# A change to a kernel

A Trainium2 kernel in raw Bass. Each change is traced through the code before it is run; then its result is given, and at the end why.

## The inputs

From the reference program:

~~~python
D_MODEL = 1024
BATCH = 1
SEQ = 512
DEPTH = 1
GRID_W = 64
CTX_LEN = 256
N_Q_HEADS = 8
N_KV_HEADS = 2
HEAD_DIM = 64
GROUP = N_Q_HEADS // N_KV_HEADS
ATTN_DIM = N_Q_HEADS * HEAD_DIM
KV_DIM = N_KV_HEADS * HEAD_DIM
CONV_DIM = D_MODEL - ATTN_DIM
MIX_DIM = ATTN_DIM + CONV_DIM
CONV_K = 3
OFF_K = ATTN_DIM
OFF_V = OFF_K + KV_DIM
OFF_B = OFF_V + KV_DIM
OFF_C = OFF_B + CONV_DIM
OFF_U = OFF_C + CONV_DIM
MIX_IN_DIM = OFF_U + CONV_DIM
D_FF = 2816
N_MOD = 9
ROPE_THETA = 10000.0
Q_BLOCK = 128
ATTN_SCALE = HEAD_DIM ** -0.5
EPS = 1e-6
D_MIX = D_MODEL
RET_HEADS = 4
RET_WIDTH = D_MIX // 2
RET_DK = RET_WIDTH // RET_HEADS
RET_DV = RET_WIDTH // RET_HEADS
GLA_HEADS = 4
GLA_WIDTH = D_MIX - RET_WIDTH
GLA_DV = GLA_WIDTH // GLA_HEADS
GLA_DK = GLA_DV // 2
GLA_RANK = 16
GLA_GATE_NORM = 16.0
CHUNK = 64
ROPE_BASE = 10000.0
N_KEYS = 128
N_EXPERTS = N_KEYS * N_KEYS
PEER_HEADS = 8
PEER_TOPK = 16
PEER_DQ = 256
PEER_BLOCK = 128
N_MOD_2 = 6
IN_COLS = sum(IN_SIZES)
def setup_inputs(seed=0):
    out = dict(first_inputs(seed))
    for name, value in second_inputs(seed + 1).items():
        if name != "x":
            out[name + "_2"] = value
    return out
def setup_inputs(seed=0):
    import zlib
    import numpy as np
    out = dict(_drawn_inputs(seed))
    spreads = {}
    factors = {'norm_ffn1': 4.836,
     'q_norm': 8.0,
     'k_norm': 8.0,
     'attn_out_norm': 3.888,
     'conv_out_norm': 3.896,
     'norm_ffn2': 5.283,
     'norm1_w_2': 5.11,
     'norm2_w_2': 4.561,
     'gla_gk_bias_f_2': 7.121,
     'gla_gk_bias_b_2': 7.716,
     'norm_f_w_2': 2.837}
    for name, (base, spread) in spreads.items():
        noise = np.random.default_rng([zlib.crc32(name.encode()), seed]).standard_normal(out[name].shape)
        drawn = base * np.exp(spread * noise) if base else spread * noise
        out[name] = __import__('jax').numpy.asarray(drawn.astype(out[name].dtype))
    for name, factor in factors.items():
        out[name] = (out[name] * factor).astype(out[name].dtype)
    return out
~~~

## The kernel

This version passes the check below. Parts that the changes do not touch are left out, as marked.

~~~python
from contextlib import ExitStack
import concourse.bass as bass
import numpy as np
from concourse import mybir
F32 = mybir.dt.float32
F32R = mybir.dt.float32r
U32 = mybir.dt.uint32
I32 = mybir.dt.int32
ALU = mybir.AluOpType
ACT = mybir.ActivationFunctionType
AX_X = mybir.AxisListType.X
ds = bass.ds
P = 128
D = 1024
KD = D // P
T = 512
C = 256
TC = T + C
HALF = TC // 2
FF = 2816
FT = FF // P
EPS = 1e-6
W_RING = 4
TILE = KD * P
SLOT = 4096
FIRST_MODS = 2 * KD
ADA_TILES = 9 * KD
MOD_TILES = 6 * KD
MOD_COLS = 4 * P
ADA_GROUPS, MOD_GROUPS = ADA_TILES * P // MOD_COLS, MOD_TILES * P // MOD_COLS
# ... lines 31 to 39 stand in the diff
RET_SCALE = 128 ** -0.5
GLA_SCALE = 64 ** -0.5
CHUNK = 64
NCH = T // CHUNK
GATE_NORM = 16.0
PEER_H, PEER_K, N_KEYS = 8, 16, 128
# ... lines 46 to 48 left out
BATCH = 4
SEARCH_PARTS = 14
CREDIT = 2
UNIT = {}
# ... lines 53 to 59 left out
    UNIT[_name] = _at
    _at += _n
BY_FEATURE, BY_TOKEN = (0, 1, 3, 5), (2, 4, 6, 7)
TILE_OF, TILE_END = {}, []
# ... lines 64 to 76 left out
TILE_FREE = [0] * W_RING + TILE_END[:-W_RING]
# ... lines 78 to 92 left out
N_ROWS = _at
N_BIAS = ADA_TILES + MOD_TILES
CONST = {}
# ... lines 96 to 102 stand in the diff
N_DX, N_DC = 896, 640
N_DIST = T + N_DC
N_VEC_DMAS = 26
# ... lines 106 to 109 left out
def constants():
    t = np.zeros((P, N_CONST), np.float32)
    def put(name, value):
        at, n = CONST[name]
        t[:, at:at + n] = value
# ... lines 115 to 118 left out
    pairs, halves = np.zeros((P, P)), np.zeros((P, P))
# ... lines 120 to 126 left out
    put("causal_f", same & (p[:, None] <= p[None, :]))
    put("causal_b", same & (p[:, None] >= p[None, :]))
    reset = np.ones(TC)
    reset[0:T:CHUNK], reset[T] = 0.0, 0.0
# ... lines 131 to 136 stand in the diff
        put(f"mean{n}", 1.0 / n)
    tok, rope = np.arange(T), []
    for name, dim, place in (("pairs", HD, (p % 64) // 2), ("halves", 128, p % 64)):
# ... lines 140 to 163 left out
def build(nc, a, out):
    with ExitStack() as ctx:
# ... lines 166 to 172 left out
        def sem(name):
            return ctx.enter_context(nc.semaphore(name))
        acc = pb("acc", [P, 4, 512])
        mod_ps = pb("mod_ps", [P, 512])
        sums = pb("sums", [P, 2, 512])
        misc = pb("misc", [P, 512])
# ... lines 179 to 182 left out
        modw, modw_parts = sb_split("modw", 2 * TILE)
        arena, arena_parts = sb_split("arena", 17148)
        vec = sb("vec", 256)
        cond = sb("cond", 32)
        mods = sb("mods", 2 * N_BIAS)
        gains = sb("gains", 5 * 16)
        halfg = sb("halfg", 2 * 16)
        squares, squares_parts = sb_split("squares", 2 * TC)
        rstd, rstd_parts = sb_split("rstd", TC)
        tmp, tmp_parts = sb_split("tmp", TC)
# ... lines 193 to 197 left out
        modrows, modrows_parts = sb_split("modrows", MOD_COLS)
        def c_(name, parts=P):
            at, n = CONST[name]
            return cst[0:parts, at:at + n]
# ... lines 202 to 204 left out
        ident, ones = c_("ident"), c_("ones")
        x_ = resid[:, :].rearrange("p (j t) -> p j t", j=KD)
        lo768 = hid[:, KD * TC:].rearrange("p (j t) -> p j t", j=KD)
        lo512 = hid[:, KD * TC:KD * TC + KD * T].rearrange("p (j t) -> p j t", j=KD)
        Wlo = wring[:, 0:SLOT].rearrange("p (s k n) -> p s k n", s=W_RING, k=KD)
        hi768r, lo768r = (hid_parts[:, KD * TC * i:KD * TC * (i + 1)].rearrange("p (j t) -> p j t", j=KD) for i in range(2))
# ... lines 211 to 217 stand in the diff
        hgate = halfg[:, :].rearrange("p (n k c) -> p n k c", n=2, k=KD)
        sq = squares[:, :].rearrange("p (s t) -> p s t", s=2)
        def ar(at, *shape):
            n = int(np.prod(shape))
# ... lines 222 to 239 left out
        lo_ff768, lo_ff512 = (arena_parts[:, 0:FT * t].rearrange("p (f t) -> p f t", f=FT) for t in (TC, T))
        hi_ff768 = ([(tmp_parts[:, 0:HALF], tmp_parts[:, HALF:TC]), (rstd_parts[:, 0:HALF], rstd_parts[:, HALF:TC])]
# ... lines 242 to 244 left out
        hi_ff512 = [(hid_parts[:, T * f:T * (f + 1)],) for f in range(FT)]
        sg = squares[:, 0:1024].rearrange("p (s t) -> p s t", s=2)
# ... lines 247 to 267 left out
        pair = ([wring[:, 2 * D * i:2 * D * (i + 1)] for i in range(4)] + [arena[:, 4096 + 2 * D * i:4096 + 2 * D * (i + 1)] for i in range(2)]
# ... lines 269 to 291 left out
        tok_loaded, tok2_loaded = sem("tok_loaded"), sem("tok2_loaded")
        const_loaded, vec_loaded = sem("const_loaded"), sem("vec_loaded")
        dist_loaded, keys_loaded = sem("dist_loaded"), sem("keys_loaded")
        w_loaded = [sem(f"w_loaded{i}") for i in range(W_RING)]
# ... lines 296 to 302 stand in the diff
        acc_free = [sem(f"acc_free{i}") for i in range(2)]
        rows_zeroed, vec_turned, vec_ready, cond_ready = sem("rows_zeroed"), sem("vec_turned"), sem("vec_ready"), sem("cond_ready")
        sq_ready, sq_used, rstd_ready = sem("sq_ready"), sem("sq_used"), sem("rstd_ready")
        h_scaled, h_ready, x1_ready = sem("h_scaled"), sem("h_ready"), sem("x1_ready")
        silu_ready = sem("silu_ready")
        dve_step, act_step = sem("dve_step"), sem("act_step")
        normed = sem("normed")
        copied = sem("copied")
        negmax_ready, exp_ready, prob_ready = sem("negmax_ready"), sem("exp_ready"), sem("prob_ready")
        probT_ready, probT_act, probT_dve = sem("probT_ready"), sem("probT_act"), sem("probT_dve")
        o_ready, o_copied = sem("o_ready"), sem("o_copied")
        mods_ready, conv_ready = sem("mods_ready"), sem("conv_ready")
        pairs_loaded, halves_loaded = sem("pairs_loaded"), sem("halves_loaded")
        decay_abs, decay_exp, la_ready, ln_ready = sem("decay_abs"), sem("decay_exp"), sem("la_ready"), sem("ln_ready")
        dist_arg, dist_exp, dist_done = sem("dist_arg"), sem("dist_exp"), sem("dist_done")
        gla_arg, gla_exp, gla_kd, gla_qk = sem("gla_arg"), sem("gla_exp"), sem("gla_kd"), sem("gla_qk")
        gla_states, gla_o = sem("gla_states"), sem("gla_o")
        rowsrc_ready, tile_read = sem("rowsrc_ready"), sem("tile_read")
        pair_loaded = [sem(f"pair_loaded{i}") for i in range(N_PAIRS)]
        idx_ready = sem("idx_ready")
        top_ready, p_exp_ready, topk_step = sem("top_ready"), sem("p_exp_ready"), sem("topk_step")
        dots_done, gelu_ready, weights_ready = sem("dots_done"), sem("gelu_ready"), sem("weights_ready")
        diag_ready, up_used = sem("diag_ready"), sem("up_used")
# ... lines 326 to 331 left out
        def pairs(eng, steps, body, first=0):
# ... lines 333 to 343 left out
        def _(pe):
# ... lines 345 to 366 left out
            def stat(tiles, t, weights):
                for j in range(tiles):
                    stat_tile(j, tiles, t, weights)
            def mod_half(o, weights, blk, half):
                for j in range(4):
                    mm = nc.tensor.matmul(o[32 * j:32 * j + 2, :], cnd[:, blk, 4 * half + j, :], weights[:, j, :],
                                          start=(half == 0), stop=(half == 1), skip_group_check=True)
                mm.then_inc(mod_half_done, 1)
            def mod_turn(group):
                pe.wait_ge(modrows_ready, group + 1)
# ... lines 377 to 392 stand in the diff
                nc.tensor.matmul(o, wh, low, start=False, stop=False)
                return nc.tensor.matmul(o, wl, high, start=False, stop=last)
            def to_features(u, src):
# ... lines 396 to 399 left out
                mm.then_inc(acc_ready, 1)
# ... lines 401 to 406 left out
            nc.tensor.transpose(misc[:, 128:128 + N_BIAS], rows2[0:N_BIAS, :],
                                ident[0:N_BIAS, 0:N_BIAS]).then_inc(vec_turned, 1)
# ... lines 409 to 413 left out
                nc.tensor.matmul(bank, c_("zero"), cst[:, 0:512], start=True, stop=True)
            for group in range(FIRST_GROUPS):
                for half in range(2):
                    pe.wait_ge(first_loaded[2 * group + half], 16)
                    mod_half(acc[:, group, :], Mfirst[2 * group + half], 0, half)
# ... lines 419 to 429 stand in the diff
                        b = 2 * (u0 % 2)
                        pe.wait_ge(acc_free[u0 % 2], i * halves + (u0 // 2 + 1))
                        for m in range(2):
                            s = s0 + 2 * sub + m
                            if hf == 0:
                                pe.wait_ge(w_ready, i * 4 + (s + 1))
                            for k in range(KD):
                                if isinstance(i, int) and q == 0 and m == 0:
                                    pe.wait_ge(h_ready, h_before + k + 1)
# ... lines 439 to 454 stand in the diff
                    for c, (first, stop) in enumerate(CHUNKS):
                        s = TILE_OF[name] + 3 * j + c
                        pe.wait_ge(w_ready, s + 1)
                        for f in range(first, stop):
                            if j == 0:
                                pe.wait_ge(ff_ready, ff_before + f + 1)
                            for hf in range(len(high[f])):
                                mm = split_product(acc[:, b + hf, 0:width], s % W_RING, f - first, P, high[f][hf],
# ... lines 463 to 475 stand in the diff
                pe.wait_ge(w_ready, s + 1)
                for hf in range(halves):
                    for i, k in enumerate(order):
                        if arriving and hf == 0:
# ... lines 480 to 482 left out
                mm.then_inc(acc_ready, 1)
            def to_tokens(u, features):
# ... lines 485 to 487 left out
                mm.then_inc(acc_ready, 1)
# ... lines 489 to 557 left out
            stat(4, T, c_("mean512"))
            for t in range(KD):
                feature_tile(UNIT["mix_out"] + t, TILE_OF["mix_out"] + t, mix_hir, mixTr,
# ... lines 561 to 575 stand in the diff
            stat(KD, TC, c_("mean1024"))
            s = TILE_OF["proj"]
            def both(name, s):
# ... lines 579 to 636 left out
            for d in range(2):
                base = UNIT[f"gla{d}"]
# ... lines 639 to 665 left out
                def gla_out(h):
                    emptied(pe, base + 5 + h)
                    for r in range(4):
                        nc.tensor.matmul(banks[h][:, r * P:(r + 1) * P], gv[:, r, h * P:(h + 1) * P],
                                         gP[:, h % 2, r * P:(r + 1) * P], start=(d == 0 and r == 0), stop=False,
                                         skip_group_check=True)
# ... lines 672 to 746 left out
        def _(act):
# ... lines 748 to 752 left out
            def run(o, i, func, **kw):
                return nc.scalar.activation(o, i, func, **kw)
# ... lines 755 to 759 left out
            def halves(o):
                return o.rearrange("p (a t) -> p a t", a=2)
            def stat(tiles, t, source, used=0, meanwhile=(), only=None):
                for j in range(tiles):
                    x1 = source(j)
                    if n.sq >= 2:
                        act.wait_ge(sq_used, n.sq - 1 if only is None else n.sq)
                    run(sq[:, n.sq % 2 if only is None else only, 0:t], x1, ACT.Square).then_inc(sq_ready, 1)
                    n.sq += 1
                for s in meanwhile:
                    high_part(s)
                act.wait_ge(sq_used, n.sq)
                o, mean = (logs[:, 0:T], sums[:, 0, :]) if t == T else (halves(logs[:, :]), sums[:, :, 0:HALF])
                link(run(o, mean, ACT.Ln, bias=c_("eps")))
                if used:
                    act.wait_ge(normed, used)
                run(rstd[:, 0:t], logs[:, 0:t], ACT.Exp, scale=-0.5).then_inc(rstd_ready, 1)
            def shift(norm, high, low, tile, t, stage):
                act.wait_ge(mods_ready, stage)
# ... lines 779 to 784 left out
            def high_part(s, turn=0):
                act.wait_ge(w_loaded[s % W_RING], turn * 16 + (s // W_RING + 1) * 16)
                cols, blocks = 32 if s == TILE_OF["w_out"] - 1 else P, 6 if isinstance(turn, int) and s + turn * W_RING in SHORT_TILES else KD
                run(Whir[:, s % W_RING, 0:blocks, 0:cols], Wlo[:, s % W_RING, 0:blocks, 0:cols], ACT.Copy).then_inc(w_high, 1)
            def ahead(s):
                s += W_RING
                if s < N_TILES:
# ... lines 792 to 832 stand in the diff
            for name in ("q_norm", "k_norm"):
                for hf in range(2):
                    at = ROWS[name][0]
                    act.dma_start(rows1[at:at + 1, hf * 64:(hf + 1) * 64], a[name]).then_inc(vec_loaded, 16)
            act.dma_start(rows2[0:ADA_TILES, :], flat(a["b_ada"]).rearrange("(r q) -> r q", q=P)).then_inc(vec_loaded, 16)
            act.dma_start(rows2[ADA_TILES:N_BIAS, :], flat(a["b_mod_2"]).rearrange("(r q) -> r q", q=P)).then_inc(vec_loaded, 16)
            act.dma_start(dec[:, 0:4], a["ret_decay_f_2"].to_broadcast([P, 4])).then_inc(vec_loaded, 16)
            act.dma_start(dec[:, 4:8], a["ret_decay_b_2"].to_broadcast([P, 4])).then_inc(vec_loaded, 16)
# ... lines 841 to 847 stand in the diff
                run(x_[:, :, r * P:(r + 1) * P], wide(b).rearrange("p (j t) -> p j t", j=KD), ACT.Copy).then_inc(acc_free[u % 2], 1)
            act.wait_ge(vec_ready, 1)
            for blk, pair in enumerate((("c", "c_ctx"), ("c_2", "c_ctx_2"))):
                for w, name in enumerate(pair):
                    run(cnd[:, blk, :, w], v_(name, 0, KD), ACT.Silu).then_inc(cond_ready, 1)
            emptied(act, UNIT["tokens"] + 4)
            emptied(act, UNIT["tokens"] + 5)
            stat(KD, TC, lambda j: x_[:, j, :])
            act.wait_ge(decay_abs, 1)
            run(dec[:, 16:24], dec[:, 8:16], ACT.Exp, scale=-1.0).then_inc(decay_exp, 1)
# ... lines 858 to 872 stand in the diff
                    ins.then_inc(ff_high, 1)
            def updated(name, j, t):
                emptied(act, UNIT[name] + j)
                return x_[:, j, 0:t]
            def behind_chunks(name, j, t):
# ... lines 878 to 887 stand in the diff
            shift(1, hi768r, lo768, 3 * KD, TC, 2)
            def take(name, t, o, func=ACT.Copy, cols=T):
# ... lines 890 to 892 left out
                run(o, src, func).then_inc(acc_free[u % 2], 1)
# ... lines 894 to 904 left out
            run(vtok, wide(b, 6 * P).rearrange("p (r n) -> p r n", r=6), ACT.Copy).then_inc(acc_free[u % 2], 1)
# ... lines 906 to 922 left out
            for step in range(32 + 4):
# ... lines 924 to 931 left out
                if 3 <= step < 35:
# ... lines 933 to 936 left out
                    run(probT[:, (u // 4) % 2, 0:3, (u % 4) * P:(u % 4 + 1) * P],
                        sums[:, 0, 0:HALF].rearrange("p (r n) -> p r n", r=3), ACT.Copy).then_inc(probT_act, 1)
                if step >= 7 and (step - 7) % 4 == 0 or step == 35:
# ... lines 940 to 942 left out
                    run(mixT[rows, h // 2, :], misc[rows, :], ACT.Copy).then_inc(o_copied, 1)
# ... lines 944 to 953 left out
            def behind(name):
                s = TILE_OF[name]
                for j in range(KD - W_RING):
                    ahead(s + j)
# ... lines 958 to 966 stand in the diff
                emptied(act, UNIT["tokens2"] + 1)
                return x_[:, j, :]
            s0 = TILE_OF["proj"]
            stat(KD, TC, renormed, meanwhile=range(s0, s0 + W_RING))
# ... lines 971 to 1031 left out
            for d in range(2):
                base = UNIT[f"gla{d}"]
# ... lines 1034 to 1089 left out
            def expert_weights(i, b):
                part = slice(b * BATCH, (b + 1) * BATCH)
                first = i * PEER_K + b * BATCH
# ... lines 1093 to 1114 left out
        def _(dve):
# ... lines 1116 to 1124 left out
            def free(ins, u):
                ins.then_inc(acc_free[u % 2], 1)
            def wide(b, cols=1024):
                return acc[:, b:b + 2, :].rearrange("p a n -> p (a n)")[:, 0:cols]
            def halves(o):
                return o.rearrange("p (a t) -> p a t", a=2)
            def stat():
                n.job += 1
                dve.wait_ge(rstd_ready, n.job)
            def scale(norm, high, low, part, t, tile):
                kinds = ((0, 0, T), (1, T, TC))[:1 if t == T else 2]
                for j in range(KD + 1):
                    if j < KD:
                        for c, lo, up_to in kinds:
                            ins = V.scalar_tensor_tensor(low[:, j, lo:up_to], x_[:, j, lo:up_to], gain[:, norm, j, c:c + 1], rstd[:, lo:up_to],
                                                         ALU.mult, ALU.mult)
                        ins.then_inc(h_scaled, 1)
                    if j >= 1:
                        dve.wait_ge(h_high, 8 * norm + j)
                        for c, lo, up_to in kinds:
                            ins = V.scalar_tensor_tensor(part[:, j - 1, lo:up_to], low[:, j - 1, lo:up_to],
                                                         mod[:, tile + j - 1, c:c + 1], high[:, j - 1, lo:up_to], ALU.add, ALU.subtract)
                        ins.then_inc(h_ready, 1)
# ... lines 1148 to 1155 stand in the diff
                for norm, name, tile in gain_of:
                    ins = V.scalar_tensor_tensor(gain[:, norm], mod[:, tile:tile + KD, :], 1.0,
                                                 v_(name, 0, KD).unsqueeze(2).to_broadcast([P, KD, 2]), ALU.add, ALU.mult)
                for ffn, tile in half_of:
                    ins = V.tensor_scalar(hgate[:, ffn], mod[:, tile:tile + KD, :], 0.5, None, ALU.mult)
                ins.then_inc(mods_ready, 1)
                dve.wait_ge(mods_ready, stage)
# ... lines 1163 to 1182 stand in the diff
                    width = ff.shape[2] // len(high[f])
                    for hf, part in enumerate(high[f]):
# ... lines 1185 to 1191 stand in the diff
                    parts = [(0, 0, T, 0, 0)] if sides == 1 else [(0, 0, HALF, 0, 0), (0, HALF, T, 1, 0), (1, T, TC, 1, T - HALF)]
                    for kind, lo, hi_, bank, at in parts:
                        x1 = x_[:, j, lo:hi_]
# ... lines 1195 to 1202 stand in the diff
                b = unit(u)
                free(V.tensor_copy(x_[:, :, r * P:(r + 1) * P], wide(b).rearrange("p (j t) -> p j t", j=KD)), u)
            dve.wait_ge(vec_turned, 1)
            V.tensor_copy(vec[:, 0:N_ROWS], misc[:, 0:N_ROWS])
            V.tensor_copy(vec[:, 128:128 + N_BIAS], misc[:, 128:128 + N_BIAS]).then_inc(vec_ready, 1)
            dve.wait_ge(vec_ready, 1)
            dve.wait_ge(vec_loaded, 16 * N_VEC_DMAS)
            V.scalar_tensor_tensor(dec[:, 8:16], dec[:, 0:8], -1.0, dec[:, 0:8], ALU.mult, ALU.max).then_inc(decay_abs, 1)
            for group in range(FIRST_GROUPS):
                if group:
# ... lines 1213 to 1219 stand in the diff
            link(V.tensor_scalar(s2, z, 2.0, None, ALU.add))
            link(V.reciprocal(s2, s2))
            link(V.tensor_tensor(s_, z, s2, ALU.mult))
            link(V.tensor_tensor(s2, s_, s_, ALU.mult))
            link(V.tensor_scalar(series, s2, 1.0 / 19, None, ALU.mult))
            for odd in range(17, 1, -2):
                link(V.scalar_tensor_tensor(series, series, 1.0 / odd, s2, ALU.add, ALU.mult))
            link(V.scalar_tensor_tensor(series, series, 1.0, s_, ALU.add, ALU.mult))
            link(V.tensor_scalar(least, dec[:, 0:8], 0.0, None, ALU.min))
# ... lines 1229 to 1237 stand in the diff
            scale(1, hi768r, lo768, lo768r, TC, 3 * KD)
            u = UNIT["v"]
            b = unit(u)
            free(V.tensor_copy(halves(sq[:, 0, :]), acc[:, b:b + 2, 0:HALF]), u)
# ... lines 1242 to 1248 left out
            for t in range(5):
                width, dst = (T, qT[:, t, :]) if t < 4 else (TC, kT)
# ... lines 1251 to 1276 left out
            for step in range(32 + 3):
# ... lines 1278 to 1289 left out
                if step >= 3:
# ... lines 1291 to 1294 left out
                    V.tensor_copy(probT[:, (u // 4) % 2, 3:6, (u % 4) * P:(u % 4 + 1) * P],
                                  sums[:, 1, 0:HALF].rearrange("p (r n) -> p r n", r=3)).then_inc(probT_dve, 1)
# ... lines 1297 to 1301 left out
            def gated_residual(name, gate_tile):
                for j in range(KD):
                    u = UNIT[name] + j
                    b = unit(u)
                    free(V.scalar_tensor_tensor(x_[:, j, 0:T], acc[:, b, :], mod[:, gate_tile + j, 0:1], x_[:, j, 0:T],
                                                ALU.mult, ALU.add), u)
# ... lines 1308 to 1318 stand in the diff
                free(V.tensor_copy(x_[:, :, T + r * P:T + (r + 1) * P], wide(b).rearrange("p (j t) -> p j t", j=KD)), u)
            stat()
# ... lines 1321 to 1377 left out
            for d in range(2):
                base = UNIT[f"gla{d}"]
# ... lines 1380 to 1384 left out
                else:
                    link(ins)
                    for pr in range(2):
                        G4 = chunks(gG[:, pr, 0:T])
                        ins = V.tensor_tensor(chunks(gE[:, pr, 0:T]), G4[:, :, CHUNK - 1:CHUNK].to_broadcast([P, NCH, CHUNK]), G4, ALU.subtract)
                    link(ins)
                    for pr in range(2):
                        ins = V.tensor_tensor(gE[:, pr, 0:T], gE[:, pr, 0:T], la[:, d, pr, 0:T], ALU.add)
# ... lines 1393 to 1397 left out
                    V.scalar_tensor_tensor(gqz[:, h, :], gq[:, h // 2, :], c_("head_rows")[:, h % 2:h % 2 + 1], e[:, h // 2, 0:T],
                                           ALU.mult, ALU.mult).then_inc(gla_qk, 1)
# ... lines 1400 to 1403 left out
                for pr in range(2):
                    if d == 0:
                        G4 = chunks(gG[:, pr, 0:T])
                        V.tensor_tensor(chunks(gE[:, pr, 0:T]), G4[:, :, CHUNK - 1:CHUNK].to_broadcast([P, NCH, CHUNK]), G4, ALU.subtract)
                        ins = V.tensor_tensor(gE[:, pr, T:TC], gG[:, pr, TC - 1:TC].to_broadcast([P, C]), gG[:, pr, T:TC], ALU.subtract)
                    else:
                        ins = V.tensor_tensor(gE[:, pr, :], gG[:, pr, :], la[:, d, pr, :], ALU.subtract)
# ... lines 1411 to 1420 left out
                for pr in range(2):
                    u = base + 3 + pr
                    b = unit(u)
                    for i in range(NCH - 1):
                        c = order[i]
                        ins = V.scalar_tensor_tensor(gS[:, pr, order[i + 1], :], gS[:, pr, c, :], gla_decay[:, pr, c:c + 1],
# ... lines 1427 to 1456 left out
            for w in range(2):
                for j in range(KD):
                    col = mod[:, ADA_TILES + 5 * KD + j, 0:1] if w == 0 else v_("norm_f_w_2", j)
# ... lines 1460 to 1516 left out
            def picked_keys(i):
                tops(i, 11)
                for m in range(2):
                    half = pick[:, 16 * m:16 * m + 16, :]
                    ins = V.tensor_tensor(half, half, key_no[:, 16 * m:16 * m + 16].unsqueeze(1).to_broadcast([P, 16, 16]), ALU.mult)
# ... lines 1522 to 1662 left out
        def _(sp):
# ... lines 1664 to 1666 left out
            def tile_load(s, w, tile, cols=P, free=None):
                if free is None and s - W_RING in CHUNK_USED:
                    sp.wait_ge(chunk_used, CHUNK_USED[s - W_RING])
                else:
                    if free is None:
                        free = TILE_FREE[s]
# ... lines 1673 to 1679 left out
            def ffn_in(name, w, halves):
                s0 = TILE_OF[name]
                def step(i):
                    for f in range(2):
                        for m in range(2):
                            s = s0 + 2 * f + m
                            free = TILE_FREE[s] if isinstance(i, int) else i * 2 * halves + (UNIT[name] + (f - 1) * halves)
                            tile_load(s, w, i * 2 + (f + m * FT), free=free)
                step(0)
                with sp.Fori(1, FT // 2) as i:
                    step(i)
            def ffn_out(name, w):
                for q in range(OUT_TILES):
                    s, (first, stop) = TILE_OF[name] + q, CHUNKS[q % 3]
                    if s - W_RING in CHUNK_USED:
                        sp.wait_ge(chunk_used, CHUNK_USED[s - W_RING])
                    else:
                        sp.wait_ge(acc_ready, TILE_FREE[s])
                    src = w[q // 3, :, first * P:stop * P].rearrange("p (f n) -> p f n", n=P)
                    sp.dma_start(Wlo[:, s % W_RING, 0:stop - first, :], src).then_inc(w_loaded[s % W_RING], 16)
# ... lines 1700 to 1751 left out
~~~

## The check

Each version is built for the chip and then run in the instruction-level simulator with its race detector on. The run must end, and the outputs must be finite and agree with the reference within bounds. A version can fail by a data race, a semaphore race, a deadlock, NaN or inf, wrong values, a read of memory that it has not written, or a refusal by the build. The simulator fills memory that was never written with NaN and refuses most reads of bytes that still belong to an earlier tile.

## Change 1, to the kernel above

~~~diff
--- before.py
+++ after.py
@@ -31,9 +31,9 @@
 N_GROUPS = ADA_GROUPS + MOD_GROUPS
 FIRST_GROUPS = FIRST_MODS * P // MOD_COLS
 FIRST_HALVES = 2 * FIRST_GROUPS
-ADA_STEPS = (ADA_GROUPS - FIRST_GROUPS) // 2
-IN_HALVES = FIRST_HALVES + 2 * FT
-IN_GROUPS = IN_HALVES // 2
+N_PAIRS_OF_GROUPS = (N_GROUPS - FIRST_GROUPS) // 2
+EARLY_PAIRS = FT // 2 - 1
+QUARTERS = 8
 CHUNKS = ((0, 8), (8, 16), (16, 22))
 OUT_TILES = KD * len(CHUNKS)
 HEADS, KV_HEADS, HD = 8, 2, 64
@@ -96,7 +96,7 @@
 _at = 0
 for _name, _n in (("ident", P), ("ones", P), ("blk64", P), ("swap_pairs", P), ("swap_halves", P),
                   ("dup0", P), ("dup1", P), ("causal_f", P), ("causal_b", P), ("chunk_reset", TC),
-                  ("head_rows", 2), ("sel", 2), ("iota16", 16), ("eps", 1), ("zero", P), ("mean1024", P), ("mean512", P), ("mean128", P)):
+                  ("head_rows", 2), ("sel", 2), ("sel_pair", 4), ("iota16", 16), ("eps", 1), ("zero", P), ("mean1024", P), ("mean512", P), ("mean128", P)):
     CONST[_name] = (_at, _n)
     _at += _n
 N_CONST = _at
@@ -131,6 +131,7 @@
     put("chunk_reset", reset[None, :])
     put("head_rows", np.stack([p < 64, p >= 64], 1) * GLA_SCALE)
     put("sel", np.stack([p % 32 == 0, p % 32 == 1], 1))
+    put("sel_pair", p[:, None] == 32 * np.arange(4)[None, :])
     put("iota16", np.arange(16)[None, :])
     put("eps", EPS)
     for n in (1024, 512, 128):
@@ -211,7 +212,8 @@
         hi512r, lo512r = (hid_parts[:, KD * TC * i:KD * TC * i + KD * T].rearrange("p (j t) -> p j t", j=KD) for i in range(2))
         Wlor, Whir = (wring_parts[:, SLOT * i:SLOT * (i + 1)].rearrange("p (s k n) -> p s k n", s=W_RING, k=KD) for i in range(2))
         mix_hir, mixTr, y_hir, yTr = (arena_parts[:, at:at + KD * T].rearrange("p (j t) -> p j t", j=KD) for at in (0, 11272, 4096, 0))
-        Mw = modw[:, 0:2048].rearrange("p (k n) -> p k n", k=4)
+        Mw = modw[:, 0:2048].rearrange("p (s k n) -> p s k n", s=2, k=2)
+        mod_sums = [tmp[:, 0:MOD_COLS], rstd[:, 0:MOD_COLS], squares[:, 1024:1536], arena[:, 16384:16384 + MOD_COLS]]
         cnd = cond[:, :].rearrange("p (b k c) -> p b k c", b=2, k=KD)
         mod = mods[:, :].rearrange("p (t c) -> p t c", c=2)
         gain = gains[:, :].rearrange("p (n k c) -> p n k c", n=5, k=KD)
@@ -296,7 +298,7 @@
         w_high, w_ready = sem("w_high"), sem("w_ready")
         ff_high, ff_ready, chunk_used = sem("ff_high"), sem("ff_ready"), sem("chunk_used")
         h_high, y_high, y_ready = sem("h_high"), sem("y_high"), sem("y_ready")
-        mod_loaded = sem("mod_loaded")
+        mod_loaded, mod_used, mod_step = [sem(f"mod_loaded{i}") for i in range(2)], sem("mod_used"), sem("mod_step")
         first_loaded = [sem(f"first_loaded{i}") for i in range(FIRST_HALVES)]
         mod_half_done, modrows_ready, mod_turned = sem("mod_half_done"), sem("modrows_ready"), sem("mod_turned")
         acc_ready = sem("acc_ready")
@@ -377,16 +379,17 @@
                 for t in range(4):
                     mm = nc.tensor.matmul(mod_ps[:, ds(group * 8 + 2 * t, 2)], modrows[:, t * P:(t + 1) * P], c_("sel"), start=True, stop=True)
                 mm.then_inc(mod_turned, 1)
-            def mod_later(half, group, blk, landed, first=False, stage=0):
-                if stage:
-                    pe.wait_ge(mods_ready, stage)
-                if half == 0:
-                    if first:
-                        pe.wait_ge(modrows_ready, group)
-                    else:
-                        mod_turn(group - 1)
-                pe.wait_ge(mod_loaded, landed)
-                mod_half(misc, Mw, blk, half)
+            def mod_add(pairs):
+                pe.wait_ge(mod_used, pairs * QUARTERS)
+                for j in range(4):
+                    mm = nc.tensor.matmul(misc[32 * j:32 * j + 2, :], ones[:, 0:2], mod_sums[j], start=True, stop=True, skip_group_check=True)
+                mm.then_inc(mod_half_done, 1)
+            def mod_turn_pair(pair, count):
+                pe.wait_ge(modrows_ready, count)
+                for t in range(4):
+                    mm = nc.tensor.matmul(mod_ps[:, :].rearrange("p (g t c) -> p g t c", t=4, c=2)[:, ds(pair * 2 + FIRST_GROUPS, 2), t, :],
+                                          modrows[:, t * P:(t + 1) * P], c_("sel_pair").rearrange("p (g c) -> p g c", g=2), start=True, stop=True)
+                mm.then_inc(mod_turned, 1)
             def split_product(o, s, k, cols, high, low, first, last):
                 wh, wl = Whir[:, s, k, 0:cols], Wlor[:, s, k, 0:cols]
                 nc.tensor.matmul(o, wh, high, start=first, stop=False)
@@ -419,11 +422,11 @@
                 if group:
                     mod_turn(group - 1)
             mod_turn(FIRST_GROUPS - 1)
-            def ffn_in(name, width, halves, h_before, mods=False):
+            def ffn_in(name, width, halves, h_before):
                 units = 2 * halves
                 high, low = (hi768r, lo768r) if halves == 2 else (hi512r, lo512r)
                 base, s0 = UNIT[name], TILE_OF[name]
-                def step(i, blk):
+                def step(i):
                     for q in range(units):
                         sub, hf = q // halves, q % halves
                         u0 = base + q
@@ -439,16 +442,23 @@
                                 at = slice(hf * width, (hf + 1) * width)
                                 mm = split_product(acc[:, b + m, 0:width], s % W_RING, k, P, high[:, k, at], low[:, k, at], k == 0, k == KD - 1)
                         mm.then_inc(acc_ready, 1)
-                        if mods:
-                            mod_later(q % 2, i * 2 + (FIRST_GROUPS + q // 2), blk, i * 64 + 16 * (q + 1), isinstance(i, int) and q == 0, 1 if isinstance(i, int) else 0)
-                step(0, 0)
-                if mods:
-                    for start, stop, blk in ((1, ADA_STEPS, 0), (ADA_STEPS, FT // 2, 1)):
-                        with pe.Fori(start, stop) as i:
-                            step(i, blk)
+                        if halves == 2 and not (isinstance(i, int) and i == 0):
+                            if q == 0:
+                                mod_add(i)
+                            if q == 1:
+                                mod_turn_pair(i - 1, i + FIRST_GROUPS)
+                        u = i * units + q if halves == 1 else 0
+                        if halves == 1 and u in (4, 8, 12):
+                            mod_add(EARLY_PAIRS + u // 4)
+                        if halves == 1 and u in (5, 9, 13):
+                            mod_turn_pair(EARLY_PAIRS + u // 4 - 1, FIRST_GROUPS + EARLY_PAIRS + u // 4)
+                step(0)
+                if halves == 1:
+                    for i in range(1, FT // 2):
+                        step(i)
                 else:
                     with pe.Fori(1, FT // 2) as i:
-                        step(i, 0)
+                        step(i)
             def ffn_out(name, width, high, low, ff_before, between):
                 for j in range(KD):
                     b = begin(UNIT[name] + j)
@@ -463,13 +473,11 @@
                                                    low[:, f, hf * width:(hf + 1) * width], f == 0, f == FT - 1)
                         mm.then_inc(chunk_used if c < 2 else acc_ready, 1)
                         between(j, c)
-            ffn_in("ffn1_in", HALF, 2, 0, mods=True)
-            def last_turn_and_stat(j, c):
-                if j == 0 and c == 0:
-                    mod_turn(IN_GROUPS - 1)
+            ffn_in("ffn1_in", HALF, 2, 0)
+            def between_stat(j, c):
                 if j and c == 1:
                     stat_tile(j - 1, KD, TC, c_("mean1024"), only=1)
-            ffn_out("ffn1_out", HALF, hi_ff768, lo_ff768, 0, last_turn_and_stat)
+            ffn_out("ffn1_out", HALF, hi_ff768, lo_ff768, 0, between_stat)
             stat_tile(KD - 1, KD, TC, c_("mean1024"), only=1)
             def feature_tile(u, s, high, low, width=T, halves=1, cols=P, arriving=None, order=range(KD)):
                 b = begin(u)
@@ -561,15 +569,11 @@
                              arriving=(y_ready, 0) if t == 0 else None, order=(4, 5, 6, 7, 0, 1, 2, 3))
             stat(KD, T, c_("mean1024"))
             ffn_in("ffn2_in", T, 1, 16)
-            def last_groups_and_stat(j, c):
+            def between_stat2(j, c):
                 if j and c == 1:
                     stat_tile(j - 1, KD, T, c_("mean1024"))
-                if c == 2:
-                    half = IN_HALVES + j
-                    mod_later(half % 2, half // 2, 1, 16 * (half - FIRST_HALVES + 1), first=j == 0)
-            ffn_out("ffn2_out", T, hi_ff512, lo_ff512, FT, last_groups_and_stat)
+            ffn_out("ffn2_out", T, hi_ff512, lo_ff512, FT, between_stat2)
             stat_tile(KD - 1, KD, T, c_("mean1024"))
-            mod_turn(N_GROUPS - 1)
             pe.wait_ge(tok2_loaded, 32)
             for r in range(2):
                 to_features(UNIT["tokens2"] + r, tok2[:, r, :])
@@ -792,41 +796,22 @@
                     high_part(s)
             def high_of(dst, src, j):
                 run(dst[:, j, :], src[:, j, :], ACT.Copy).then_inc(y_high, 1)
-            def mod_load(w, group, half, done):
-                if done is not None:
-                    act.wait_ge(mod_half_done, done)
-                act.dma_start(Mw, w.rearrange("g p (h k n) -> g p h k n", h=2, k=4)[ds(group, 1), :, half, :, :].rearrange("g p k n -> (g p) k n")
-                              ).then_inc(mod_loaded, 16)
-            def silus(name, width, halves, mods=False):
+            def mod_load(x):
+                if x >= 2:
+                    act.wait_ge(mod_used, x - 1)
+                group = FIRST_GROUPS + x // 4
+                w, group = (a["w_ada"], group) if group < ADA_GROUPS else (a["w_mod_2"], group - ADA_GROUPS)
+                act.dma_start(Mw[:, x % 2, :, :], w[group].rearrange("p (q k n) -> p q k n", q=4, k=2)[:, x % 4, :, :]).then_inc(mod_loaded[x % 2], 16)
+            def silus(name, width, halves, first_quarter, stop_quarter):
                 base, s0, units = UNIT[name], TILE_OF[name], 2 * halves
-                def step(i, w=None):
-                    for q in range(units):
-                        u0 = base + q
-                        act.wait_ge(acc_ready, i * units + (u0 + 1))
-                        run(sg[:, u0 % 2, 0:width], acc[:, 2 * (u0 % 2), 0:width], ACT.Silu).then_inc(silu_ready, 1)
-                        if q % halves == halves - 1:
-                            for m in range(2):
-                                high_part(s0 + W_RING + 2 * (q // halves) + m, i)
-                        if mods and not (isinstance(i, int) and i == FT // 2 - 1 and q == units - 1):
-                            group, source = i * 2 + (FIRST_GROUPS + (q + 1) // 2), w
-                            if isinstance(i, int):
-                                source = a["w_ada"] if group < ADA_GROUPS else a["w_mod_2"]
-                            if source is a["w_mod_2"]:
-                                group = group - ADA_GROUPS
-                            mod_load(source, group, (q + 1) % 2, i * units + (FIRST_HALVES + q + 1))
-                if not mods:
-                    step(0)
-                    with act.Fori(1, FT // 2 - 1) as i:
-                        step(i)
-                    step(FT // 2 - 1)
-                    return
-                step(0)
-                with act.Fori(1, ADA_STEPS - 1) as i:
-                    step(i, a["w_ada"])
-                step(ADA_STEPS - 1)
-                with act.Fori(ADA_STEPS, FT // 2 - 1) as i:
-                    step(i, a["w_mod_2"])
-                step(FT // 2 - 1)
+                for u in range(units * FT // 2):
+                    act.wait_ge(acc_ready, base + u + 1)
+                    run(sg[:, (base + u) % 2, 0:width], acc[:, 2 * ((base + u) % 2), 0:width], ACT.Silu).then_inc(silu_ready, 1)
+                    if u % halves == halves - 1:
+                        for m in range(2):
+                            high_part(s0 + W_RING + 2 * (u // halves) + m)
+                    for x in range(first_quarter + 2 * u + 2, min(first_quarter + 2 * u + 4, stop_quarter)):
+                        mod_load(x)
             act.dma_start(cst[:, :], a["const"]).then_inc(const_loaded, 16)
             at, rows = ROWS["conv_w"]
             act.dma_start(rows1[at:at + rows, :], a["conv_w"].rearrange("l k (j q) -> (l k j) q", q=P)).then_inc(vec_loaded, 16)
@@ -841,7 +826,8 @@
             act.wait_ge(rows_zeroed, 1)
             act.dma_start(gkup[0:16, 0:256], a["gla_gk_up_f_2"][0]).then_inc(vec_loaded, 16)
             act.dma_start(gkup[16:32, 256:512], a["gla_gk_up_b_2"][0]).then_inc(vec_loaded, 16)
-            mod_load(a["w_ada"], FIRST_GROUPS, 0, None)
+            mod_load(0)
+            mod_load(1)
             for r in range(1, 6, 2):
                 u = UNIT["tokens"] + r
                 b = unit(u)
@@ -858,15 +844,15 @@
             for s in range(W_RING):
                 high_part(s)
             shift(0, hi768r, lo768, 0, TC, 1)
-            silus("ffn1_in", HALF, 2, mods=True)
+            silus("ffn1_in", HALF, 2, 0, EARLY_PAIRS * QUARTERS)
             def ff_parts(name, first, ff, high):
+                if name == "ffn1_out":
+                    act.wait_ge(mod_turned, FIRST_GROUPS + EARLY_PAIRS)
                 for f in range(FT):
                     for u in range(first + f * len(high[f]), first + (f + 1) * len(high[f])):
                         emptied(act, u)
                     if name == "ffn2_out" and f == 0 or name == "ffn1_out" and f == 2:
                         act.wait_ge(acc_ready, UNIT[name])
-                    if name == "ffn1_out" and f == 18:
-                        act.wait_ge(mod_turned, IN_GROUPS)
                     width = ff.shape[2] // len(high[f])
                     for hf, dst in enumerate(high[f]):
                         ins = run(dst, ff[:, f, hf * width:(hf + 1) * width], ACT.Copy)
@@ -878,10 +864,6 @@
                 for q in range(3 * j + W_RING, min(3 * j + W_RING + 3, OUT_TILES)):
                     high_part(TILE_OF[name] + q)
                 return updated(name, j, t)
-            def behind_chunks_and_group(name, j, t):
-                half = IN_HALVES + j
-                mod_load(a["w_mod_2"], half // 2 - ADA_GROUPS, half % 2, half)
-                return behind_chunks(name, j, t)
             ff_parts("ffn1_out", UNIT["ffn1_in"], ff768, hi_ff768)
             s0 = TILE_OF["mix_in"]
             stat(KD, TC, lambda j: behind_chunks("ffn1_out", j, TC), meanwhile=range(s0, s0 + W_RING), only=1)
@@ -958,9 +940,11 @@
                 stat(KD, T, lambda j: updated(name, j, T), meanwhile=range(s + KD, s + KD + W_RING))
             behind("mix_out")
             shift(2, hi512r, lo512, 6 * KD, T, 2)
-            silus("ffn2_in", T, 1)
+            for x in range(2):
+                mod_load(EARLY_PAIRS * QUARTERS + x)
+            silus("ffn2_in", T, 1, EARLY_PAIRS * QUARTERS, N_PAIRS_OF_GROUPS * QUARTERS)
             ff_parts("ffn2_out", UNIT["ffn2_in"], ff512, hi_ff512)
-            stat(KD, T, lambda j: behind_chunks_and_group("ffn2_out", j, T))
+            stat(KD, T, lambda j: behind_chunks("ffn2_out", j, T))
             def renormed(j):
                 act.wait_ge(x1_ready, j + 1)
                 emptied(act, UNIT["tokens2"])
@@ -1148,8 +1132,8 @@
             def low_of(part, y, high, j, count):
                 dve.wait_ge(y_high, count)
                 V.tensor_tensor(part[:, j, :], y[:, j, :], high[:, j, :], ALU.subtract).then_inc(y_ready, 1)
-            def modulation(stage, first, last, gain_of, half_of):
-                dve.wait_ge(mod_turned, last // 4)
+            def modulation(stage, turned, first, last, gain_of, half_of):
+                dve.wait_ge(mod_turned, turned)
                 link(V.tensor_tensor(mod[:, first:last, :],
                                      mod_ps[:, 2 * first:2 * last].rearrange("p (t c) -> p t c", c=2),
                                      vec[:, 128 + first:128 + last].unsqueeze(2).to_broadcast([P, last - first, 2]), ALU.add))
@@ -1163,20 +1147,41 @@
             def mod_rows(source, group):
                 dve.wait_ge(mod_half_done, group * 2 + 2)
                 V.tensor_copy(modrows[:, :], source).then_inc(modrows_ready, 1)
-            def swiglu(name, width, sides, done, mods=False):
-                units, base = 2 * sides, UNIT[name]
-                def step(i):
-                    for q in range(units):
-                        u0 = base + q
-                        sub, hf = q // sides, q % sides
-                        dve.wait_ge(silu_ready, i * units + (done + q + 1))
-                        free(V.tensor_tensor(arena[:, ds(i * 2 * width * sides + (sub * sides + hf) * width, width)],
-                                             sg[:, u0 % 2, 0:width], acc[:, 2 * (u0 % 2) + 1, 0:width], ALU.mult), u0)
-                        if mods and q % 2 == 1:
-                            mod_rows(misc[:, :], i * 2 + (FIRST_GROUPS + q // 2))
-                step(0)
-                with dve.Fori(1, FT // 2) as i:
-                    step(i)
+            def mod_rows_of_pair(pair):
+                dve.wait_ge(mod_half_done, FIRST_HALVES + pair + 1)
+                dve.wait_ge(mod_turned, FIRST_GROUPS + pair)
+                V.tensor_copy(modrows[:, :], misc[:, :]).then_inc(modrows_ready, 1)
+            def mod_quarter(x):
+                pair, group, kq = x // QUARTERS, FIRST_GROUPS + x // 4, x % 4
+                blk = 0 if group < ADA_GROUPS else 1
+                dve.wait_ge(mod_loaded[x % 2], 16 * (x // 2 + 1))
+                for k in range(2):
+                    for c in range(2):
+                        o, col = mod_sums[x // 4 % 2 * 2 + c], cnd[:, blk, 2 * kq + k, c:c + 1]
+                        if k == 0 and kq == 0:
+                            ins = V.tensor_scalar(o, Mw[:, x % 2, k, :], col, None, ALU.mult)
+                        else:
+                            if k == 1:
+                                dve.wait_ge(mod_step, 3 * x + 1 + c)
+                            elif c == 0:
+                                dve.wait_ge(mod_step, 3 * x)
+                            else:
+                                dve.wait_ge(mod_used, x)
+                            ins = V.scalar_tensor_tensor(o, Mw[:, x % 2, k, :], col, o, ALU.mult, ALU.add)
+                        ins.then_inc(mod_used if k == 1 and c == 1 else mod_step, 1)
+            def swiglu(name, width, sides, done, first_pair, stop_pair):
+                base = UNIT[name]
+                for u in range(2 * sides * FT // 2):
+                    f, hf = u // sides, u % sides
+                    dve.wait_ge(silu_ready, done + u + 1)
+                    free(V.tensor_tensor(arena[:, (f * sides + hf) * width:(f * sides + hf + 1) * width], sg[:, (base + u) % 2, 0:width],
+                                         acc[:, 2 * ((base + u) % 2) + 1, 0:width], ALU.mult), base + u)
+                    pair = first_pair + u // 4
+                    if u % 4 == 0 and first_pair < pair <= stop_pair:
+                        mod_rows_of_pair(pair - 1)
+                    if pair < stop_pair:
+                        mod_quarter(pair * QUARTERS + u % 4 * 2)
+                        mod_quarter(pair * QUARTERS + u % 4 * 2 + 1)
             def ff_parts(ff, high, low, before):
                 for f in range(FT):
                     dve.wait_ge(ff_high, before + f + 1)
@@ -1185,7 +1190,7 @@
                         at = slice(hf * width, (hf + 1) * width)
                         ins = V.tensor_tensor(low[:, f, at], ff[:, f, at], part, ALU.subtract)
                     ins.then_inc(ff_ready, 1)
-            def residual(name, sides, ffn, mods=False):
+            def residual(name, sides, ffn):
                 for j in range(KD):
                     u = UNIT[name] + j
                     b = unit(u)
@@ -1195,8 +1200,6 @@
                         ins = V.scalar_tensor_tensor(x1, acc[:, b + bank, at:at + hi_ - lo], hgate[:, ffn, j, kind:kind + 1], x1,
                                                      ALU.mult, ALU.add)
                     free(ins, u)
-                    if mods and j % 2 == 1:
-                        mod_rows(misc[:, :], IN_GROUPS + j // 2)
             V.memset(gkup[:, :], 0.0).then_inc(rows_zeroed, 1)
             for r in range(0, 6, 2):
                 u = UNIT["tokens"] + r
@@ -1213,7 +1216,7 @@
                     dve.wait_ge(mod_turned, group)
                 mod_rows(acc[:, group, :], group)
             stat()
-            modulation(1, 0, FIRST_MODS, [(0, "norm_ffn1", KD)], [])
+            modulation(1, FIRST_GROUPS, 0, FIRST_MODS, [(0, "norm_ffn1", KD)], [])
             scale(0, hi768r, lo768, lo768r, TC, 0)
             dve.wait_ge(decay_exp, 1)
             z, s_, s2, series, least = (dec[:, 16 + 8 * i:24 + 8 * i] for i in range(5))
@@ -1229,9 +1232,9 @@
             link(V.scalar_tensor_tensor(dec[:, 8:16], series, -2.0, least, ALU.mult, ALU.add))
             V.tensor_scalar(dec[:, 16:20], dec[:, 12:16], -1.0, None, ALU.mult)
             link(V.tensor_scalar(dec[:, 20:24], dec[:, 12:16], 640.0 + P, None, ALU.mult))
-            swiglu("ffn1_in", HALF, 2, 0, mods=True)
+            swiglu("ffn1_in", HALF, 2, 0, 0, EARLY_PAIRS)
             ff_parts(ff768, hi_ff768, lo_ff768, 0)
-            modulation(2, FIRST_MODS, ADA_TILES, [(1, "norm_mix", 4 * KD), (2, "norm_ffn2", 7 * KD)],
+            modulation(2, FIRST_GROUPS + (ADA_GROUPS - FIRST_GROUPS) // 2, FIRST_MODS, ADA_TILES, [(1, "norm_mix", 4 * KD), (2, "norm_ffn2", 7 * KD)],
                        [(0, 2 * KD), (1, 8 * KD)])
             residual("ffn1_out", 2, 0)
             stat()
@@ -1308,11 +1311,11 @@
             gated_residual("mix_out", 5 * KD)
             stat()
             scale(2, hi512r, lo512, lo512r, T, 6 * KD)
-            swiglu("ffn2_in", T, 1, 44)
+            swiglu("ffn2_in", T, 1, 44, EARLY_PAIRS, N_PAIRS_OF_GROUPS)
             ff_parts(ff512, hi_ff512, lo_ff512, FT)
-            residual("ffn2_out", 1, 1, mods=True)
+            residual("ffn2_out", 1, 1)
             blk2 = ADA_TILES
-            modulation(3, blk2, N_BIAS, [(3, "norm1_w_2", blk2 + KD), (4, "norm2_w_2", blk2 + 4 * KD)], [])
+            modulation(3, FIRST_GROUPS + N_PAIRS_OF_GROUPS, blk2, N_BIAS, [(3, "norm1_w_2", blk2 + KD), (4, "norm2_w_2", blk2 + 4 * KD)], [])
             for r in range(2):
                 u = UNIT["tokens2"] + r
                 b = unit(u)
~~~

### Trace

1. Hunks in order.
   - Constants: N_PAIRS_OF_GROUPS, EARLY_PAIRS and QUARTERS replace the step counts.
   - "sel_pair" adds 4 columns to `cst`.
   - `Mw` becomes two slots of [2,512]. `mod_sums` aliases tmp, rstd, squares 1024:1536 and arena 16384:16896.
   - Semaphores: mod_loaded becomes two; mod_used and mod_step are new.
   - PE: `mod_add` and `mod_turn_pair` (misc, mod_ps) replace `mod_later`. ffn_in is rewritten, and the calls in ffn1_out and ffn2_out are removed.
   - ACT: `mod_load(x)`, unrolled `silus`, and an ff_parts wait that moves from f == 18 to the front.
   - DVE: `mod_quarter`, `mod_rows_of_pair`, unrolled `swiglu`, new thresholds in `modulation`, and `residual` without rows.

2. Numbers. ADA_GROUPS = 72·128/512 = 18, MOD_GROUPS = 12, N_GROUPS = 30, FIRST_GROUPS = 4, FIRST_HALVES = 8. Hence 13 pairs, EARLY_PAIRS = 10 and x runs over 0..103. Pairs 0..6 hold groups 4..17 (w_ada) and pairs 7..12 hold groups 18..29 (w_mod_2). No pair mixes the two matrices, since 4+14 = 18.

3. Arithmetic. The old load split a row as `(h k n)` with h=2, k=4. The new one is `(q k n)` with q=4, k=2, so block index is 2·kq+k, matching `cnd[:, blk, 2 * kq + k, c:c + 1]`. The sums are j = 2·(group parity)+c. `ones[:, 0:2]` sums the partitions into rows 32j and 32j+1. sel_pair column m picks row 32m, and `g=2` makes m = 2g+c. The output column is (2·pair+4+g)·8+2t+c, which is the old `group * 8 + 2 * t` layout. Values agree. Is misc finite in the unselected rows? The old code also copied all of `misc[:, :]` and multiplied it by `sel`, with zeros there, so the same rows already had to be finite. Between the two FFNs misc receives attention outputs, which are data.

4. DVE chain inside a quarter. k0c0 raises mod_step to 3x+1, k0c1 to 3x+2, k1c0 to 3x+3, and k1c1 raises mod_used to x+1. k1 waits 3x+1+c: each waits on its own writer. In the next quarter k0c0 waits 3(x+1) = 3x+3 and k0c1 waits mod_used x+1. For x=80 the counts are 240 and 80, consistent. At kq = 0 the write is fresh. k1c0 carries no mod_used increment; does a mod_used wait cover it? It precedes k1c1 in the DVE queue, which the Trainium skill calls strict FIFO, and the two `V.tensor_copy` into vec with one `vec_ready` rest on the same order.

5. Loads. Slot x%2: load x waits mod_used x-1, meaning quarter x-2 finished. DVE waits `16 * (x // 2 + 1)` on that slot's own semaphore, and the next load on it comes only after that quarter. x=2 waits 1, x=79 waits 78, x=80 waits 79, x=103 waits 102. One DMA in flight per semaphore, which is what the Trainium skill asks.

6. ffn1 trips. After u=0 DVE does x=0,1; after u=3 x=6,7, giving mod_used 8. PE at i=1, q=0 finishes unit 4, then `mod_add(1)` waits 8, and mod_half_done becomes 9. DVE at u=4 waits 8+0+1 = 9 and mod_turned 4, then copies to modrows (ready 5). PE at q=1 waits 1+4 = 5 and turns pair 0. Middle i=5: mod_used 40, half 13, modrows 9. Last i=10: mod_used 80, half 18, rows 14, turned 14. All counts meet.

7. Are the sums overwritten while PE reads them? At u=4i, `mod_rows_of_pair` stands before `mod_quarter`, and its mod_half_done wait covers the read. misc is rewritten only after PE's own modrows_ready wait at q=1. modrows is rewritten only after `FIRST_GROUPS + pair` turns.

8. Cycle search. ACT after silu u blocks on mod_used 2u+1 and 2u+2, which DVE supplies at u. DVE at u=4i needs PE's mod_add(i), after unit 4i's matmuls. Those need tiles s0+4i and s0+4i+1, whose high parts ACT made at u=4i-3, and bank freeing from unit 4i-2. mod_add needs quarters through u=4i-1. Every edge points backwards, so no loop.

9. ffn2 trips. pair = 10+u//4, quarters run at u=0..11, rows at u=4, 8, 12. PE at u=4 waits `mod_add(11)` = 88, at u=12 waits 104. Turns at 5, 9, 13 take pairs 10, 11, 12 with counts 15, 16, 17. `modulation(3, 17, ...)` matches. The unrolled i makes `isinstance(i, int)` true every trip, adding only h_ready waits already met. Silus tiles s0+4+2u+m equal the former loop's, and the ffn1 ones likewise end at s0+47.

10. Does arena 16384:16896 collide with ff768, which fills 22·768 = 16896? Those columns are f=21, written at u=42 and 43. The last reader, mod_add(10), is awaited at u=40. ff512 ends at 11264 and mixTr at 15368, so ffn2 is clear of the printed users. Users in the left-out arena lines cannot be checked.

11. tmp and rstd become hi_ff768 for f=0,1. ACT's ff_parts first waits mod_turned 14, after all mod_add reads, and no load past x=79 is issued before it; that also subsumes the old wait at f == 18. Before ffn1, rstd and squares are last read for scale(0) and its statistics; DVE passed rstd_ready and the final h_high. sg ends at 1024, so squares 1024:1536 is apart. After ffn2, ACT writes sq only after the acc_ready of every ffn2_in unit; PE completes matmuls in program order, so unit 21 follows mod_add(13).

12. cnd is now read by DVE without cond_ready. The `silu_ready` wait comes from ACT instructions after the four cnd writes, on the same queue.

13. PSUM mod_ps: `modulation(2, 11, ...)` could overlap PE turning pairs 7..9, a bank conflict. DVE gets there only after ff_parts, whose ff_high follows ACT's wait for 14. For modulation(1), the first turn needs modrows 5, later on DVE. The removed mods_ready wait is thus covered.

14. Build legality. Output partitions 0/32/64/96 follow mod_half. `i - 1` appears in a dynamic index as the old `group - 1` did. cst grows 16 bytes per partition, and three semaphores are added. Operands are fp32 in SBUF, starting at the same partition.

15. Forecast: no printed line gives a fault. The riskiest access is the sum in arena 16384:16896 shared with ff768, closed by `dve.wait_ge(mod_half_done, FIRST_HALVES + pair + 1)` at u=40 before u=42. What remains is unseen users of tmp and the upper arena. A pass is expected.

Verdict before the run: it passes the check (chance of passing: 80 in 100).

### Result

The version passed the check. It also gave the right result on a Trainium2 chip.

## Why change 1 passed

A near version failed with a semaphore race:

~~~text
SemaphoreRace: DVE (I-12429) waits for semaphore $118 mod_loaded >= 16, which can be met by Activation (I-9036) (incremented it to 16) and also by Activation (I-9037) (incremented it to 32): on hardware the wait may pass after either.
~~~

From that version to this one:

~~~diff
--- before.py
+++ after.py
@@ -299,5 +299,5 @@
         ff_high, ff_ready, chunk_used = sem("ff_high"), sem("ff_ready"), sem("chunk_used")
         h_high, y_high, y_ready = sem("h_high"), sem("y_high"), sem("y_ready")
-        mod_loaded, mod_used, mod_step = sem("mod_loaded"), sem("mod_used"), sem("mod_step")
+        mod_loaded, mod_used, mod_step = [sem(f"mod_loaded{i}") for i in range(2)], sem("mod_used"), sem("mod_step")
         first_loaded = [sem(f"first_loaded{i}") for i in range(FIRST_HALVES)]
         mod_half_done, modrows_ready, mod_turned = sem("mod_half_done"), sem("modrows_ready"), sem("mod_turned")
@@ -802,5 +802,5 @@
                 group = FIRST_GROUPS + x // 4
                 w, group = (a["w_ada"], group) if group < ADA_GROUPS else (a["w_mod_2"], group - ADA_GROUPS)
-                act.dma_start(Mw[:, x % 2, :, :], w[group].rearrange("p (q k n) -> p q k n", q=4, k=2)[:, x % 4, :, :]).then_inc(mod_loaded, 16)
+                act.dma_start(Mw[:, x % 2, :, :], w[group].rearrange("p (q k n) -> p q k n", q=4, k=2)[:, x % 4, :, :]).then_inc(mod_loaded[x % 2], 16)
             def silus(name, width, halves, first_quarter, stop_quarter):
                 base, s0, units = UNIT[name], TILE_OF[name], 2 * halves
@@ -1155,5 +1155,5 @@
                 pair, group, kq = x // QUARTERS, FIRST_GROUPS + x // 4, x % 4
                 blk = 0 if group < ADA_GROUPS else 1
-                dve.wait_ge(mod_loaded, 16 * (x + 1))
+                dve.wait_ge(mod_loaded[x % 2], 16 * (x // 2 + 1))
                 for k in range(2):
                     for c in range(2):
~~~

The easiest place to break is the new double buffer for the modulation weights. `mod_load(0)` and `mod_load(1)` are issued back to back with no wait, because of `if x >= 2:`, so two DMAs are in flight. The earlier kernel had one `Mw` buffer, and each later load waited on `mod_half_done`.

The near version counted both slots on one `mod_loaded`. Its message says that the DVE wait for 16 can be met by I-9036 or by I-9037. These are likely loads 0 and 1, with the wait in quarter 0. The message says that on hardware the wait may pass after either, and the Trainium skill's DMA page gives the rule: engine completions of a later DMA can fill the count, so each in-flight slot needs its own semaphore.

Here `mod_loaded[x % 2]` receives load x, and DVE waits for `16 * (x // 2 + 1)`. Load x+2, the next on that semaphore, waits for `mod_used` x+1, which the last instruction of quarter x raises. So only load x can supply the last 16, and its slot is not overwritten while it is read.

The borrowed sums hold too: `dve.wait_ge(mod_half_done, FIRST_HALVES + pair + 1)` at u=40 waits for 18 before u=42 and u=43 write arena 16384:16896. ACT's wait for `mod_turned` 14 protects tmp and rstd.

The trace in hindsight. The forecast was right. Step 5 decided it: the recount gives waits of 1, 78, 79 and 102 for loads 2, 79, 80 and 103, and one DMA in flight per semaphore. Steps 6 and 9 recount to 14 and 17 turns, step 10 to 22·768 = 16896.

The doubt left in steps 10 and 15, unseen users of the upper arena and of tmp, is settled for the simulator by the pass; those lines are left out. Step 3's finite misc rows rest on what the earlier kernel needed and on unprinted writes; the check found no NaN. The trace closed the two-slot risk without singling it out: step 15 called the arena sum the riskiest access, while the near version failed at the load semaphore.

To carry over. When a single DMA buffer becomes two slots with both loads in flight, check that each slot has its own semaphore and that the next load on it waits for the quarter that consumed the previous one.
